# A change to a kernel

A Trainium2 kernel in raw Bass. Each change is traced through the code before it is run; then its result is given, and at the end why.

## The inputs

From the reference program:

~~~python
D_MODEL = 1024
BATCH = 1
SEQ = 256
DEPTH = 2
D_FF = 2816
N_EVEN = (DEPTH + 1) // 2
N_ODD = DEPTH // 2
N_ADA = 9
EPS = 1e-6
NEG_INF = -1e30
Q_BLOCK = 128
CONV_WIDTH = 512
CONV_GROUPS = 8
CONV_TAPS = 3
MLA_HEADS = 8
MLA_NOPE = 64
MLA_ROPE = 32
MLA_V = 64
Q_LORA = 256
KV_LORA = 128
ROPE_THETA = 10000.0
HY_IN = 3 * CONV_WIDTH + Q_LORA + KV_LORA + MLA_ROPE
HY_MIX = CONV_WIDTH + MLA_HEADS * MLA_V
NSA_HEADS = 16
NSA_KV_HEADS = 2
NSA_GROUP = NSA_HEADS // NSA_KV_HEADS
NSA_DK = 64
CMP_BLOCK = 32
CMP_STRIDE = 16
CMP_HID = 128
SLC_BLOCK = 64
N_SEL = 8
WINDOW = 512
FORCE_SCORE = 1e4
NSA_KV_W = 2 * NSA_KV_HEADS * NSA_DK
NSA_IN = NSA_HEADS * NSA_DK + 3 * NSA_KV_W + 3 * NSA_HEADS
HEAD_DIM = 64
MEM_DIM = D_MODEL // 4
MEM_HEADS = MEM_DIM // HEAD_DIM
MEM_LEN = 256
FOX_DIM = D_MODEL - MEM_DIM
FOX_HEADS = FOX_DIM // HEAD_DIM
CONV_DIM = D_MODEL - MEM_DIM
CONV_WIDTH_2 = 31
D_FF_2 = ((8 * D_MODEL // 3 + 127) // 128) * 128
N_EXPERTS = 8
TOP_K = 2
DEPTH_3 = 1
def setup_inputs(seed=0):
    out = dict(first_inputs(seed))
    for name, value in second_inputs(seed + 1).items():
        if name != "x":
            out[name + "_2"] = value
    for name, value in third_inputs(seed + 2).items():
        if name != "x":
            out[name + "_3"] = value
    return out
def setup_inputs(seed=0):
    import zlib
    import numpy as np
    out = dict(_drawn_inputs(seed))
    spreads = {}
    factors = {'hy_q_norm': 7.921,
     'hy_kv_norm': 8.0,
     'nsa_cmp_pe': 3.291,
     'nsa_gate_b': 6.179,
     'norm_mix_2': 4.004,
     'norm_mem_2': 8.0,
     'g_mq_2': 8.0,
     'g_mk_2': 8.0,
     'fox_g_q_2': 5.473,
     'fox_g_k_2': 4.301,
     'conv_b_in_2': 5.188,
     'conv_ln_g_2': 2.843,
     'conv_ln_b_2': 3.45,
     'q_norm_g_3': 5.06,
     'k_norm_g_3': 4.608,
     'norm_xattn_g_3': 6.756,
     'norm_mem_g_3': 4.302,
     'xq_norm_g_3': 7.039,
     'xk_norm_g_3': 6.845,
     'conv_b_3': 36.603,
     'norm_ffn_g_3': 3.67}
    for name, (base, spread) in spreads.items():
        noise = np.random.default_rng([zlib.crc32(name.encode()), seed]).standard_normal(out[name].shape)
        drawn = base * np.exp(spread * noise) if base else spread * noise
        out[name] = __import__('jax').numpy.asarray(drawn.astype(out[name].dtype))
    for name, factor in factors.items():
        out[name] = (out[name] * factor).astype(out[name].dtype)
    return out
~~~

## The kernel

This version passes the check below. Parts that the changes do not touch are left out, as marked.

~~~python
from contextlib import ExitStack
from itertools import zip_longest
import numpy as np
import concourse.bass as bass
from concourse import mybir
F32 = mybir.dt.float32
F32R = mybir.dt.float32r
BF16 = mybir.dt.bfloat16
I32 = mybir.dt.int32
ACT = mybir.ActivationFunctionType
ALU = mybir.AluOpType
AX = mybir.AxisListType.X
P = 128
S = 256
# ... lines 15 to 19 left out
HB = 4
# ... lines 21 to 57 left out
    half = 16
# ... lines 59 to 78 left out
    half = 32
# ... lines 80 to 84 left out
    tt = np.arange(S)
# ... lines 86 to 123 left out
class Count:
    def __init__(self, known=None):
        self.known, self.n, self.point, self.bank, self.specs, self.raws = known, {}, {}, {}, [], []
        self.place_of = {}
    def tick(self, sem, keys):
        self.n[sem] = self.n.get(sem, 0) + 1
        for k in keys:
            self.put(sem, k)
    def put(self, sem, key):
        v = self.n.get(sem, 0)
        assert self.point.setdefault((sem, key), v) == v, (sem, key)
    def at(self, sem, key):
        return 1 if self.known is None else self.known.point[(sem, key)]
# ... lines 137 to 146 left out
class Net:
    def __init__(self, nc, ctx, dram, out, count):
        self.nc, self.dram, self.out, self.count = nc, dram, out, count
        def sb(name, shape, dt=F32):
            return ctx.enter_context(nc.sbuf_tensor(name, shape, dt))
# ... lines 152 to 154 left out
        self.X = sb("X", [P, 8, S])
        self.ca = sb("ca", [P, 8])
        self.hh = sb("hh", [P, 8, S], F32R)
        self.hl = sb("hl", [P, 8, S], F32R)
        self.gain = sb("gain", [P, 2, 3, 8])
# ... lines 160 to 166 left out
        self.whi = sb("whi", [P, HB, CH], F32R)
        self.wlo = sb("wlo", [P, HB, CH], F32R)
        self.cst = sb("cst", [P, persist])
        self.sm = sb("sm", [P, ns])
        self.ones = sb("ones", [P, P])
# ... lines 172 to 174 left out
        self.mod = sb("mod", [P, 2, 72])
        self.gs = sb("gs", [P, 2, 512])
        self.gf = sb("gf", [P, 2, 512])
        self.cv = sb("cv", [P, 2, 512])
# ... lines 179 to 183 left out
        self.xbc = sb("xbc", [P, S])
        self.misc = sb("misc", [P, 64])
# ... lines 186 to 191 left out
        self.banks = [ctx.enter_context(nc.psum_tensor(f"ps{i}", [P, 512], F32))[:, :] for i in range(8)]
# ... lines 193 to 198 left out
    def V(self, *key):
        o = self.sat[key]
        return self.sm[:, o:o + WIDTH[key[0]]]
# ... lines 202 to 207 stand in the diff
        self.m_mv = [ar.take(2, 256) for _ in range(2)]
        free = self.AF.shape[1] - 8 * S
        af, ar = Arena(self.AF), Arena(self.AR)
        self.s_xm, self.s_tm = af.take(8, S), af.take(8, S)
        ar.n = af.n
        self.s_mh, self.s_ml = ar.take(8, S), ar.take(8, S)
        assert ar.n <= free
        ar = Arena(self.AR)
# ... lines 216 to 219 left out
        ar = Arena(self.AR)
# ... lines 221 to 253 left out
        ar = Arena(self.AR)
# ... lines 255 to 279 left out
        ar = Arena(self.AR)
        self.a_ml = ar.take(8, S)
        ar.n = af.n
# ... lines 283 to 287 left out
    def take(self, *shape):
        n = int(np.prod(shape))
        a = self.ap[:, self.n:self.n + n]
        self.n += n
        assert self.n <= self.ap.shape[1], self.n
        if len(shape) == 1:
            return a
        if len(shape) == 2:
            return a.rearrange("p (a b) -> p a b", a=shape[0])
        return a.rearrange("p (a b c) -> p a b c", a=shape[0], b=shape[1])
def flat2(a):
    return a.rearrange("p a b -> p (a b)")
# ... lines 300 to 305 left out
        self.off = [0, self.width[0]]
# ... lines 307 to 318 left out
    def __init__(self, key, sh, at=0, **fns):
        self.key, self.sh, self.at, self.fns = key, sh, at, fns
# ... lines 321 to 333 left out
class Side:
    own = None
    def __init__(self, net, e):
        self.N, self.e, self.count = net, e, net.count
        self.seen, self.held = {}, {}
        self.row, self.rt, self.base, self.span = {}, {}, 4, 4
        self.sq, self.sqs = 0, []
        self.acc = net.cv
        self.heats = self.heads = self.xn = self.rn = self.fences = self.chunks = self.raws = self.adan = self.splits = self.w4 = 0
    def wait_ge(self, sem, what):
        v = what if isinstance(what, int) else self.count.at(sem, what)
        if self.seen.get(sem, 0) < v:
            self.e.wait_ge(self.N.sem[sem], v)
            self.seen[sem] = v
    def up(self, *keys):
        self.count.tick(self.own, keys)
        return self.N.sem[self.own], 1
    def over(self, *keys):
        self.count.tick("o" + self.own, keys)
        return self.N.sem["o" + self.own], 1
# ... lines 354 to 356 left out
        self.seen, self.chunks, self.splits, self.xn, self.held, self.w4 = dict(place[0]), *place[1:4], dict(place[4]), place[5]
    def here(self):
        return self.count.n.get(self.own, 0)
    def mark(self, key):
        self.count.put(self.own, key)
    def ps(self, key):
        return self.N.banks[self.count.bank[key]]
# ... lines 364 to 370 left out
        N = self.N
# ... lines 372 to 381 left out
    def take_row(self, key):
        self.row[key] = self.rn
        self.rn += 1
        return self.row[key] % 4
# ... lines 386 to 393 left out
    def network(self):
# ... lines 395 to 416 left out
        self.ffn("ff3", 0, conv=True)
        self.finish_all()
FIRST = (("ff", 0, 0), "n")
# ... lines 420 to 425 stand in the diff
    if which[0] == "mod":
        _, l, j = which
        return net.gain[:, l, j, :], net.mod[:, l, 24 * j:24 * j + 8]
    return net.V(*which[1:]), None
class Pe(Side):
    own = "mm"
    def mm(self, out, l, r, start, stop, skip=False):
        if skip:
            return self.e.matmul(out, l, r, start=start, stop=stop, skip_group_check=True)
        return self.e.matmul(out, l, r, start=start, stop=stop)
    def mm3(self, out, lh, ll, rh, rl, start, stop, skip=False):
        self.mm(out, lh, rh, start, False, skip)
        self.mm(out, lh, rl, False, False, skip)
        return self.mm(out, ll, rh, False, stop, skip)
# ... lines 440 to 442 left out
    def take(self, key, bank=None):
        if bank is None:
            bank = self.base + self.w4 % self.span
            self.w4 += 1
        before = self.held.get(bank)
        for sem in self.count.freed_by(before):
            self.wait_ge(sem, ("free", before))
        self.held[bank] = key
        self.count.bank[key] = bank
        return self.N.banks[bank]
    def chunk(self, spec):
        i = self.chunks
        self.chunks += 1
        if len(self.count.specs) <= i:
            self.count.specs.append(spec)
        self.wait_ge("lo", i + 1)
        b = i % HB
        return i, self.N.whi[:, b, :], self.N.wlo[:, b, :]
# ... lines 461 to 469 left out
    fresh = None
    def start(self):
        self.wait_ge("dve", "ones")
        self.wait_ge("act", "warm")
    def stat(self, key, tiles, inds=None):
# ... lines 475 to 478 left out
    def stat_part(self, key, tiles, part, inds=None, first=0):
        n, b = len(tiles), self.ps((key, "ss"))
        for k in part:
            self.wait_ge("act", (key, "sq", k))
# ... lines 483 to 492 left out
        if part[-1] == n - 1:
            i.then_inc(*self.up((key, "ss")))
# ... lines 495 to 497 left out
        self.stat_part(key, tiles, (4, 5), first=4)
        self.wait_ge("dve", (key, "four"))
        self.stat_part(key, tiles, (0,), first=4)
        self.stat_part(key, tiles, (6, 7), first=4)
    def wide_sum(self, key, weights, tiles):
        b = self.take((key, "ss"))
        self.wait_ge("act", (key, "sq", 1))
        for k, x in enumerate(tiles):
            t = self.mm(b[:, 0:x.shape[-1]], weights, x, k == 0, k == len(tiles) - 1)
        t.then_inc(*self.up((key, "ss")))
    def spread(self, key, bank=None, ready=("dve", "rstd")):
        st = self.N.st[:, self.row[key] % 4, :]
        b = self.take((key, "bc"), bank)
        self.wait_ge(ready[0], (key, ready[1]))
        for tb in range(2):
            t = self.mm(b[:, tb * P:(tb + 1) * P], st[:, tb:tb + 1].to_broadcast([P, P]), self.N.ident, True, True)
        t.then_inc(*self.up((key, "bc"), ("stfree", self.row[key])))
# ... lines 515 to 533 left out
    def warm(self, n):
        b = self.take(("warm", self.heats), self.base + self.w4 % self.span)
        self.heats += 1
        w = self.N.warm
        for _ in range(n):
# ... lines 539 to 544 stand in the diff
        self.spread(key)
        self.heat(8)
        self.fresh = key
    def scale(self, key, X, which):
        pass
    def final_norm(self):
        N = self.N
        st = N.st[:, self.row["final"] % 4, :]
        b = self.take(("fox", "bc"))
        self.wait_ge("dve", ("final", "rstd"))
        for tb in range(2):
            t = self.mm(b[:, tb * P:(tb + 1) * P], st[:, tb:tb + 1].to_broadcast([P, P]), N.ident, True, True)
        t.then_inc(*self.up(("fox", "bc")))
        self.heat(6)
        self.fresh = "fox"
        self.new_x()
    def final_spread(self):
        N = self.N
        st = N.st[:, self.row["final"] % 4, :]
        b = self.take(("final", "bc"))
        self.wait_ge("dve", ("final", "rstd0"))
        for tb in range(2):
            t = self.mm(b[:, tb * P:(tb + 1) * P], st[:, 2 + tb:3 + tb].to_broadcast([P, P]), N.ident, True, True)
        t.then_inc(*self.up(("final", "bc"), ("stfree", self.row["final"])))
    def wide(self, keys, specs, h):
        N = self.N
        cs = [self.chunk(s) for s in specs]
        bs = [self.take(k) for k in keys]
        for k in range(8):
            self.ready(h, k)
            for key, (i, whi, wlo), b in zip(keys, cs, bs):
                for j in range(2):
                    o = k * S + j * P
                    t = self.mm3(b[:, j * S:(j + 1) * S], whi[:, o:o + P], wlo[:, o:o + P], N.hh[:, k, :], N.hl[:, k, :],
# ... lines 579 to 589 stand in the diff
            for k in range(nk):
                self.ready(h, k)
                for j in range(nj):
# ... lines 593 to 613 left out
    def lin(self, *a, **kw):
        for _ in self.lin_steps(*a, **kw):
            pass
    def nat_steps(self, key, spec, h, nk=8, wid=256, off=0, chunk=None, hh=None, hl=None):
        N = self.N
        i, whi, wlo = chunk or self.chunk(spec)
        hh, hl = N.hh if hh is None else hh, N.hl if hl is None else hl
        for tb in range(2):
# ... lines 622 to 639 left out
    def down_steps(self, key, f, nf, spec, hh, hl, ready, cuts=(3,)):
        i, whi, wlo = self.chunk(spec)
        tiles = [self.N.T[:, k, :] for k in range(8)]
        for j in range(8):
# ... lines 644 to 646 left out
            for k in range(2):
                o = k * 1024 + j * P
                if j == 0:
                    ready(k)
                t = self.mm3(ps, whi[:, o:o + P], wlo[:, o:o + P], hh[:, k, :], hl[:, k, :],
                             f == 0 and k == 0 and j % 2 == 0, f == nf - 1 and k == 1, skip=True)
# ... lines 653 to 659 stand in the diff
                if NEXT[key] == "final" and j in (5, 6):
                    self.stat_part(NEXT[key], tiles, (2 * j - 10, 2 * j - 9))
# ... lines 662 to 668 stand in the diff
                self.stat_part(NEXT[key], tiles, (0,))
            self.stat_part(NEXT[key], tiles, range(4, 8))
        yield
# ... lines 672 to 674 left out
    def out_steps(self, key, name, h, i, cuts=(3,)):
        return self.down_steps(key, i, 4, [(0, name, (0,), i * 256, 2, (0, 1024))], self.N.hh[:, 2 * i:2 * i + 2, :],
                               self.N.hl[:, 2 * i:2 * i + 2, :], lambda k: self.wait_ge("dve", (h, "h", 2 * i + k)), cuts)
    def out_proj(self, key, name, h, coef=None, parts=range(4)):
# ... lines 679 to 688 left out
    def ada_sums(self, g):
        N = self.N
        b = self.take(("ada", g))
        self.wait_ge("dve", ("acc", g))
# ... lines 693 to 708 left out
    def ffn(self, key, side, coef=None, conv=False):
        N = self.N
        self.fence()
        ga, gb, dn = self.ffn_specs(key)
# ... lines 713 to 724 stand in the diff
            self.ada(g, 0)
            self.ada(g, 1)
        for f in range(NF):
# ... lines 728 to 739 left out
    def attend(self, parts, fill=None, late={}, order=None):
        N = self.N
        if fill is None:
            self.fence()
        sb, tb, ob = ((4, 5), (6, 7), (0, 1)) if fill is None else ((6, 7), (5, 5), (4, 4))
# ... lines 745 to 805 left out
    def to_T(self, key, nat, c0, n, h, k0, parts, bank=None):
# ... lines 807 to 816 left out
        N = self.N
# ... lines 818 to 838 left out
        for off, n in ((1024, "qr"), (0, "qn0"), (512, "qn1")):
# ... lines 840 to 876 left out
        self.base, self.acc = 0, N.gs
# ... lines 878 to 880 left out
        self.base, self.acc = 4, N.cv
# ... lines 882 to 886 left out
        N = self.N
# ... lines 888 to 893 left out
        def lin(n, i=0):
            if n == "q":
                return self.lin_steps(("nsa", n, i), [(0, name, (0,), 0, 8, (i * 256, 256))], "nsa")
            base = {"kc0": 1024, "kc1": 1152, "ks": 1280, "kw": 1536}[n]
            return self.lin_steps(("nsa", n), [(0, name, (0,), 0, 8, dup(base))], "nsa")
# ... lines 899 to 963 left out
        def turned(g, bank=None):
# ... lines 965 to 1028 left out
        sq = self.N.gs[:, self.sq % 2, :]
# ... lines 1030 to 1055 left out
        N = self.N
# ... lines 1057 to 1062 left out
        N = self.N
        self.base, self.span = 0, 7
        self.adan = 4
        halves = ((N.s_mh, N.s_ml), (N.s_mh2, N.s_ml2))
# ... lines 1067 to 1111 left out
        N = self.N
# ... lines 1113 to 1120 left out
        N = self.N
        self.fence()
        name = "fox_w_in_2"
        def lin(n, i):
            base = {"q": i * 256, "k": 768 + i * 256, "mq": 2316}[n]
            return self.lin_steps(("fox", n, i), [(0, name, (0,), 0, 8, (base, 256))], "fox")
        def val(i):
            return self.nat_steps(("fox", "v", i), [(0, name, (0,), 0, 8, (1536 + i * 256, 256))], "fox")
        i, whi, wlo = self.chunk([(0, name, (0,), 0, 8, (2304, 12))])
# ... lines 1130 to 1141 left out
        for tb in range(2):
# ... lines 1143 to 1196 left out
        def turned(i, bank=None):
# ... lines 1198 to 1216 left out
        N = self.N
# ... lines 1218 to 1220 left out
        def lin(n, i):
            self.lin(("cv", n, i), [(0, name, (0,), 0, 8, ({"g": 768, "a": 0}[n] + i * 256, 256))], "cv")
# ... lines 1223 to 1270 left out
        N = self.N
# ... lines 1272 to 1302 left out
    def second(self, ex):
        N = self.N
        Sel, SelF = N.o_Sel, N.o_Sel.bitcast(F32)
        G = N.moes[:, 6, :].rearrange("p (t e) -> p t e", t=2)
# ... lines 1307 to 1318 left out
        for tb in range(2):
            self.tr(N.banks[2][:, tb * P:(tb + 1) * P], SelF[:, tb, :])
        for tb in range(2):
# ... lines 1322 to 1357 left out
    def gather(self, ex):
        N = self.N
        Sel, SelF = N.e_Sel, N.e_Sel.bitcast(F32)
        G = N.moes[:, 6, :].rearrange("p (t e) -> p t e", t=2)
# ... lines 1362 to 1381 left out
        N = self.N
        SelT = N.e_SelT[ex % 4]
        nf = 14
# ... lines 1385 to 1453 left out
        N = self.N
# ... lines 1455 to 1462 left out
        def lin(n, i):
            base = {"q": 512, "k": 1024}[n] + i * 256
            return self.lin_steps(("moba", n, i), [(0, name, (0,), 0, 8, (base, 256))], "moba")
# ... lines 1466 to 1546 left out
        N = self.N
        self.fence()
        def lin(n, i):
            if n == "q":
                return self.lin_steps(("x3", n, i), [(0, "w_xq_3", (0,), 0, 8, (i * 256, 256))], "x3")
            return self.lin_steps(("x3", n, i), [(0, "w_xkv_3", (0,), 0, 8, (i * 256, 256))], "mem3", hh=N.a_mh, hl=N.a_ml)
# ... lines 1553 to 1558 left out
        spread = self.spread
# ... lines 1560 to 1625 left out
class Act(Side):
    own = "act"
    def act(self, out, in_, f, *keys, **kw):
        self.e.activation(out, in_, f, **kw).then_inc(*self.up(*keys))
    def split_to(self, i):
        N = self.N
        while self.splits <= min(i, len(self.count.specs) - 1):
# ... lines 1633 to 1635 left out
            if c >= HB:
                self.wait_ge("mm", ("chunk", c - HB))
                self.wait_ge("lo", c - HB + 1)
# ... lines 1639 to 1641 left out
            self.e.activation(N.whi[:, c % HB, :], N.ring[:, c % RING, :], ACT.Copy).then_inc(N.sem["hi"], 1)
            self.count.tick("hi", ())
    def chunk(self):
        self.split_to(self.chunks + HB - 1)
        self.chunks += 1
    def ready_x(self, k):
        if self.xn == 0:
            self.wait_ge("ld_x", 16)
        else:
            self.wait_ge("dve", ("x", self.xn, k))
    def start(self):
        N = self.N
        self.wait_ge("dve", "ones")
# ... lines 1655 to 1658 left out
        self.loaded = self.here()
    def tables(self):
        N = self.N
# ... lines 1662 to 1664 left out
    loaded = 0
    def squares(self, key, X, n, ready, T):
        if n == 8:
            if self.loaded:
                self.wait_ge("act", self.loaded)
# ... lines 1670 to 1676 left out
    def root(self, key, div, G=1, func=ACT.Sqrt):
        N = self.N
        st = N.st[:, self.take_row(key), 0:2 * G]
        if self.row[key] >= 4:
            self.wait_ge("mm", ("stfree", self.row[key] - 4))
        self.wait_ge("mm", (key, "ss"))
        ss = self.sums(key, G)
        if G > 1:
            st = st.rearrange("p (a b) -> p a b", b=2)
        if func == ACT.Sqrt:
            self.act(st, ss, ACT.Sqrt, (key, "sqrt"), ("free", (key, "ss")), scale=1.0 / div, bias=N.C("eps"))
        else:
            self.act(st, ss, func, (key, "sqrt"), ("free", (key, "ss")), scale=1.0 / div)
    def sums(self, key, G=1):
        b = self.ps((key, "ss"))
# ... lines 1692 to 1694 left out
    def wide_root(self, key, div, out):
        self.wait_ge("mm", (key, "ss"))
        self.act(out, self.ps((key, "ss"))[:, 0:out.shape[-1]], ACT.Sqrt, (key, "sqrt"), ("free", (key, "ss")), scale=1.0 / div,
                 bias=self.N.C("eps"))
# ... lines 1699 to 1705 left out
    def halves(self, key, T, hh, n, shift=None):
        for k in range(n):
            self.wait_ge("dve", (key, "n", k))
            if shift is None:
                self.act(hh[:, k, :], T[:, k, :], ACT.Copy, (key, "hi", k))
            else:
                self.act(hh[:, k, :], T[:, k, :], ACT.Identity, (key, "hi", k), bias=shift[:, k:k + 1])
# ... lines 1713 to 1718 stand in the diff
            self.scale(key, X, which, n, T)
    def scale(self, key, X, which, n=8, T=None):
        N = self.N
# ... lines 1722 to 1727 stand in the diff
        st = N.st[:, self.take_row("final"), :]
        if self.row["final"] >= 4:
            self.wait_ge("mm", ("stfree", self.row["final"] - 4))
        self.wait_ge("mm", ("final", "ss"))
        ss = self.ps(("final", "ss"))[:, 0:4].rearrange("p (t c) -> p c t", c=2)
        self.act(st[:, 0:2], ss[:, 1, :], ACT.Sqrt, ("final", "sqrt"), scale=1.0 / 1024, bias=N.C("eps2"))
        self.act(st[:, 2:4], ss[:, 0, :], ACT.Sqrt, ("final", "sqrt0"), ("free", ("final", "ss")), scale=1.0 / 1024,
                 bias=N.C("eps"))
        self.new_x()
    def copy_out(self, key, dst, n=2, scale=None, done=None):
        self.wait_ge("mm", key)
        kw = {} if scale is None else {"scale": scale}
        self.act(flat2(dst[:, 0:n, :]), self.ps(key)[:, 0:n * S], ACT.Copy, done or key, ("free", key), **kw)
    def copy_halves(self, key, dst, dst2):
        half = self.N.C("half")
        self.wait_ge("mm", key)
        ps, n = self.ps(key), 2 // len(dst2)
        self.act(flat2(dst), ps, ACT.Copy, scale=half[:, 0:1])
# ... lines 1746 to 1748 left out
    def copy_nat(self, key, dst, wid=256, scale=None):
        for tb in range(2):
            self.wait_ge("mm", (key, tb))
            kw = {} if scale is None else {"scale": scale[:, tb:tb + 1]}
            self.act(dst(tb), self.ps((key, tb))[:, 0:wid], ACT.Copy, (*key, tb), ("free", (key, tb)), **kw)
# ... lines 1754 to 1757 left out
    def ffn(self, key, side, coef=None, conv=False):
        N = self.N
        f = self.fence()
# ... lines 1761 to 1768 stand in the diff
                return
            if f >= 2:
                self.wait_ge("dve", (key, "gf", f - 2))
            self.act(N.gs[:, f % 2, :], self.ps((key, "a", f)), ACT.Silu, (key, "s", f), ("free", (key, "a", f)))
# ... lines 1773 to 1780 stand in the diff
                self.act(N.gs[:, f % 2, :], N.cv[:, 0, :], ACT.Silu, (key, "s", f))
            self.wait_ge("dve", (key, "gf", f))
            if f >= 3:
                self.wait_ge("mm", (key, "dn", f - 3))
            self.act(flat2(N.f_gh[:, f % 3, :, :]), N.gf[:, f % 2, :], ACT.Copy, (key, "gh", f))
# ... lines 1786 to 1789 left out
        for f in range(NF):
            if f + 2 < NF:
                up_a(f + 2)
                up_b(f + 2)
            self.chunk()
# ... lines 1795 to 1802 stand in the diff
            if half == "a":
                self.wait_ge("act", (key, "s", f - 1))
# ... lines 1805 to 1811 stand in the diff
            self.chunk()
        self.new_x()
    def attend(self, parts, fill=None, late={}, order=None):
        N = self.N
# ... lines 1816 to 1820 left out
        for n, (p, i) in enumerate(in_order(parts, order)):
            b, sh, key = self.ps((p.key, "s", i)), p.sh, p.key
            nm, sums = N.att[:, 0, p.at + i, :], N.att[:, 1, p.at + i, :]
            for qb in range(2):
# ... lines 1825 to 1828 left out
                self.act(N.cv[:, n % 2, o], b[:, o], ACT.Exp, *([(key, "p", i), ("free", (key, "s", i))] if qb else []),
                         bias=nm[:, qb:qb + 1], accum_out=sums[:, qb:qb + 1])
# ... lines 1831 to 1838 left out
        N = self.N
# ... lines 1840 to 1844 left out
        N = self.N
# ... lines 1846 to 1904 left out
        N = self.N
# ... lines 1906 to 1911 left out
        def lin(n, i=0):
            if n == "q":
                self.copy_out(("nsa", n, i), N.n_q[:, 2 * i:2 * i + 2, :], scale=0.125)
            else:
                d, d2 = {"ks": (N.n_ks, N.n_ks2), "kw": (N.n_kw, N.n_kw2)}[n]
                self.copy_halves(("nsa", n), d, [flat2(d2)])
# ... lines 1918 to 2003 left out
        N = self.N
# ... lines 2005 to 2055 left out
        N = self.N
# ... lines 2057 to 2066 left out
        self.act(N.xbc[:, :], self.ps(("final", "bc"))[:, 0:S], ACT.Copy, ("final", "xb"), ("free", ("final", "bc")))
# ... lines 2068 to 2070 left out
        self.act(y, y, ACT.Exp, scale=-1.0)
        self.wait_ge("act", self.here())
        self.act(y, y, ACT.Ln, ("fox", "ln"), bias=N.ones[:, 0:1])
        def lin(n, i):
            d = {"q": N.x_q, "k": N.x_k, "mq": N.x_mq}[n][:, 2 * i:2 * i + 2, :]
            self.copy_out(("fox", n, i), d)
            key = "fm" if n == "mq" else f"f{n}{i}"
            m = FOX_NORMS.index(key)
            if m >= 3:
                self.wait_ge("dve", (FOX_NORMS[m - 3], "h", 1))
            self.wait_ge("act", ("fox", n, i))
            self.act(N.x_sq[key], flat2(d), ACT.Square, (key, "sq", 0), (key, "sq", 1))
# ... lines 2083 to 2146 left out
        N = self.N
# ... lines 2148 to 2179 left out
        def rest():
            for n in range(3):
                diags(12)
                yield
            diags(len(DIAGONAL))
            for j in (4, 5):
                tapped(j, "conv")
        def tapped(j, name):
            self.wait_ge("mm", ("cv", "taps", j))
            self.act(N.c_acc[:, j, :], self.ps(("cv", "tap", j))[:, 0:S], ACT.Identity, ("cv", name, j),
                     ("free", ("cv", "tap", j)), bias=N.V("conv_dw_b_2", 0)[:, j:j + 1])
# ... lines 2191 to 2204 left out
        N = self.N
# ... lines 2206 to 2222 left out
        N = self.N
# ... lines 2224 to 2256 left out
        src = self.ps((ex, "ze", g, 0)).rearrange("p (a e b) -> p e a b", a=2, e=2)
# ... lines 2258 to 2269 left out
        N = self.N
        nf = 14
        def up(ex, f):
            self.chunk()
            self.chunk()
            self.wait_ge("mm", (ex, "up", f))
            if f >= 2 or ex:
                self.wait_ge("dve", (ex, "gf", f - 2) if f >= 2 else (ex - 1, "gf", nf - 2 + f))
            self.act(N.gs[:, f % 2, 0:256], self.ps((ex, "up", f))[:, 0:256], ACT.Silu, (ex, "s", f))
# ... lines 2279 to 2308 left out
        N = self.N
# ... lines 2310 to 2314 left out
        def lin(n, i):
            d = {"q": N.t_q, "k": N.t_k}[n][:, 2 * i:2 * i + 2, :]
            self.copy_out(("moba", n, i), d)
            self.pair_squares(f"mb{n}{i}", d, "act", ("moba", n, i))
# ... lines 2319 to 2384 left out
        N = self.N
# ... lines 2386 to 2389 left out
        def lin(n, i):
            d = {"q": N.a_q, "k": N.a_k}[n][:, 2 * i:2 * i + 2, :]
            self.copy_out(("x3", n, i), d)
            self.pair_squares(f"{n}{i}", d, "act", ("x3", n, i))
# ... lines 2394 to 2452 left out
class Dve(Side):
    own = "dve"
    def tt(self, out, a, b, op, *keys):
        self.e.tensor_tensor(out, a, b, op).then_inc(*self.up(*keys))
# ... lines 2457 to 2461 left out
    def stt(self, out, a, s, b, op0, op1, *keys):
        self.e.scalar_tensor_tensor(out=out, in0=a, scalar=s, in1=b, op0=op0, op1=op1).then_inc(*self.up(*keys))
    def cp(self, out, a, *keys):
        self.e.tensor_copy(out, a).then_inc(*self.up(*keys))
# ... lines 2466 to 2469 left out
    def split_to(self, i):
        N = self.N
        while self.splits <= min(i, len(self.count.specs) - 1):
            c = self.splits
            self.splits += 1
            self.wait_ge("hi", c + 1)
            if 2 <= c < HB:
                for r in (2 * c + 4, 2 * c + 5):
                    self.wait_ge(self.count.raw_user(r), ("raw", r))
            self.e.tensor_tensor(N.wlo[:, c % HB, :], N.ring[:, c % RING, :], N.whi[:, c % HB, :].bitcast(F32),
                                 ALU.subtract).then_inc(N.sem["lo"], 1)
            self.count.tick("lo", ())
    def chunk(self):
        self.split_to(self.chunks + HB - 1)
        self.chunks += 1
    def start(self):
        self.e.memset(self.N.ones[:, :], 1.0).then_inc(*self.up("ones"))
# ... lines 2487 to 2490 left out
    def rinv(self, key, G=1):
# ... lines 2492 to 2494 left out
    def lower(self, key, T, hl, hh, tiles, shift=None):
# ... lines 2496 to 2502 left out
    def scaled_rows(self, key, out, X, gain, n, keys):
        self.wait_ge("mm", (key, "bc"))
        b = self.ps((key, "bc"))[:, 0:S]
        for k in range(n):
            self.stt(out[:, k, :], X[:, k, :], gain[:, k:k + 1], b, ALU.mult, ALU.mult, keys(k),
# ... lines 2508 to 2525 stand in the diff
        N = self.N
        row = self.take_row("final")
        self.wait_ge("act", ("final", "sqrt"))
        self.rec(N.st[:, row, 0:2], N.st[:, row, 0:2], ("final", "rstd"))
        self.new_x()
    def final_scale(self, tiles):
        N = self.N
        g = N.V("final_g")
        self.wait_ge("act", ("final", "xb"))
# ... lines 2535 to 2539 left out
    def ada_quarter(self, g, q):
        N = self.N
# ... lines 2542 to 2546 left out
        for k in range(2):
            col, w = c[:, k * 512:(k + 1) * 512], N.ca[:, 2 * q + k:2 * q + k + 1]
# ... lines 2549 to 2554 left out
    def ada_sums(self, g):
        N = self.N
        l, j = divmod(g, 18)
        m = slice(4 * j, 4 * j + 4)
        part = j // 2
        self.wait_ge("mm", ("ada", g))
        cols = N.mod[:, l, m]
        if g in DIRECT:
# ... lines 2563 to 2566 left out
            self.e.tensor_reduce(out=cols, in_=diag, axis=AX, op=ALU.add).then_inc(*self.up())
# ... lines 2568 to 2578 left out
        self.e.tensor_reduce(out=cols, in_=turned, axis=AX, op=ALU.add).then_inc(*self.up(("free", ("ada", g))))
# ... lines 2580 to 2584 left out
        N = self.N
        self.wait_ge("dve", self.here())
        mm = N.mod[:, l, part * 8:part * 8 + 8]
        if part % 3 == 1:
            self.stt(N.gain[:, l, part // 3, :], mm, 1.0, N.V("norm_g", l, part // 3), ALU.add, ALU.mult)
        elif part in (2, 8):
            self.ts(mm, mm, 0.5, None, ALU.mult, None)
        self.mark(("part", l, part))
    def finish(self, key, coef):
        N = self.N
# ... lines 2595 to 2600 stand in the diff
            keys = [("x", self.xn, j)] + ([("free", (key, "acc", j // 2))] if j % 2 else [])
            if coef is None:
                self.tt(x, x, ps, ALU.add, *keys)
# ... lines 2604 to 2611 stand in the diff
            self.wait_ge("act", (key, "sq", k + 1))
            self.tt(T[:, k, :], T[:, k, :], T[:, k + 1, :], ALU.add)
        self.wait_ge("dve", self.here())
        self.tt(T[:, 0, :], T[:, 0, :], T[:, 2, :], ALU.add, (key, "four"))
    def ffn(self, key, side, coef=None, conv=False):
        N = self.N
        f = self.fence()
# ... lines 2619 to 2630 stand in the diff
            self.wait_ge("mm", (key, "b", f))
            if f >= 2:
                self.wait_ge("act", (key, "gh", f - 2))
# ... lines 2634 to 2640 left out
            self.wait_ge("act", (key, "gh", f))
# ... lines 2642 to 2662 left out
            for q in qs:
                if q % 4 == 3:
                    self.ada_sums(first + q // 4)
# ... lines 2666 to 2682 stand in the diff
        self.finish(key, coef)
    def attend(self, parts, fill=None, late={}, order=None):
        N = self.N
# ... lines 2686 to 2735 left out
        N = self.N
# ... lines 2737 to 2744 left out
        N = self.N
# ... lines 2746 to 2752 left out
        N = self.N
# ... lines 2754 to 2821 left out
            self.tt(ang, self.ps(key)[:, 0:S], N.h_Sn, ALU.mult, ("free", key))
# ... lines 2823 to 2863 left out
        self.acc = N.gs
        self.attend([Heads("hyat", HYBRID, done=self.put_nat(0, 64, 4))], conv_side())
        self.acc = N.cv
# ... lines 2867 to 2874 left out
        N = self.N
# ... lines 2876 to 3045 left out
    def half_gain(self, col, k, s=1.0):
# ... lines 3047 to 3055 left out
        N = self.N
# ... lines 3057 to 3092 left out
        b, gain, shift = self.ps((FIRST, "bc"))[:, 0:S], *gain_of(N, ("mod", 0, 0))
# ... lines 3094 to 3110 left out
        N = self.N
# ... lines 3112 to 3131 left out
        for tb in range(2):
# ... lines 3133 to 3203 left out
        N = self.N
# ... lines 3205 to 3255 left out
        def rest():
            for _ in range(4):
                run(20)
                yield
# ... lines 3260 to 3284 left out
        N = self.N
# ... lines 3286 to 3295 left out
        bc = lambda a: a.unsqueeze(2).to_broadcast([P, 2, 8])
# ... lines 3297 to 3316 left out
        e2, ga = N.misc[:, 30:32], N.misc[:, 32:34]
# ... lines 3318 to 3324 left out
            self.tt(lo, self.ps(key).rearrange("p (t a) -> p t a", t=2), hi.bitcast(F32), ALU.subtract, ("free", key))
# ... lines 3326 to 3351 left out
        N = self.N
# ... lines 3353 to 3361 left out
        N = self.N
        RK, M = [N.moes[:, i, :].rearrange("p (t e) -> p t e", t=2) for i in (5, 7)]
        self.wait_ge("dve", ("moe", "zn"))
        for tb in range(2):
# ... lines 3366 to 3385 left out
        src = self.ps((ex, "ze", g, 1)).rearrange("p (a e b) -> p e a b", a=2, e=2)
# ... lines 3387 to 3405 left out
        def up(ex, f):
            self.chunk()
            self.chunk()
            self.wait_ge("act", (ex, "s", f))
            if f >= 2 or ex:
                self.wait_ge("mm", (ex, "turn", f - 2) if f >= 2 else (ex - 1, "turn", nf - 2 + f))
            self.tt(N.gf[:, f % 2, 0:256], N.gs[:, f % 2, 0:256], self.ps((ex, "up", f))[:, 256:512], ALU.mult, (ex, "gf", f),
                    ("free", (ex, "up", f)))
# ... lines 3414 to 3724 left out
    def chunk(self, i):
        self.e.dma_start(self.N.ring[:, i % RING, :], self.N.dram["w"][i]).then_inc(self.N.sem[f"land{i % RING}"], 16)
# ... lines 3727 to 3814 left out
~~~

## The check

Each version is built for the chip and then run in the instruction-level simulator with its race detector on. The run must end, and the outputs must be finite and agree with the reference within bounds. A version can fail by a data race, a semaphore race, a deadlock, NaN or inf, wrong values, a read of memory that it has not written, or a refusal by the build. The simulator fills memory that was never written with NaN and refuses most reads of bytes that still belong to an earlier tile. The race detector takes semaphore waits and drains, with what follows from them, as order. Queue order serves between TensorE's matmuls and transposes, except in the row-tile case below; on another engine it does not order a compute instruction's write after an earlier compute instruction's read, whatever the distance. It also counts as data races, when nothing orders them, two engines on one PSUM bank and 32-partition quadrant, reads included; two matmuls from different row tiles of one tiling mode into one bank and quadrant; and two Pool instructions in which different Q7 cores both read or both write the same 16 partitions, the cores being counted from each operand's start partition. A wait on an engine's compute instruction covers its earlier compute instructions. Most reads of SBUF or PSUM bytes last written under another tensor's name are refused, padding included.

## Change 1, to the kernel above

~~~diff
--- before.py
+++ after.py
@@ -202,6 +202,8 @@
     def lay(self):
         ar = Arena(self.AR)
         self.f_gh, self.f_gl = ar.take(3, 2, S), ar.take(3, 2, S)
+        self.uh, self.ul = ar.take(8, UP), ar.take(8, UP)
+        assert ar.n <= self.AF.shape[1] - 8 * S
         ar = Arena(self.AF)
         ar.n = self.AF.shape[1] - 8 * S
         self.m_mk = [ar.take(2, S) for _ in range(2)]
@@ -420,6 +422,9 @@
 HEAD = [(g, q) for d, p in ((2, 3), (1, 0)) for q in range(4) for g in (d, p)]
 DIRECT = (3, 0)
 CONV_ORDER = (4, 5, 0, 1, 2, 3)
+EARLY = {(("ff", 0, 1), "n"): ("mod", 0, 2), (("ff", 1, 0), "n"): ("mod", 1, 0), (("ff", 1, 1), "n"): ("mod", 1, 2),
+         "n_ffn2": ("V", "norm_ffn_2", 0), "n_ffn3": ("V", "norm_ffn_g_3", 0)}
+UP = 264
 NEXT = {("ff", 0, 0): "hy", "hyout": (("ff", 0, 1), "n"), ("ff", 0, 1): (("ff", 1, 0), "n"), ("ff", 1, 0): "nsa",
         "nsaout": (("ff", 1, 1), "n"), ("ff", 1, 1): "final", "foxout": "n_ffn2", "ff2": "cv", "cvout": "moe", "x3out": "n_ffn3"}
 def gain_of(net, which):
@@ -539,6 +544,8 @@
             self.mm(b[:, 0:S], w[:, :], w[:, :].unsqueeze(1).to_broadcast([P, 2, P]), True, True)
     def norm(self, key, X, which, n=8, T=None):
         T = self.N.T if T is None else T
+        if key in EARLY:
+            return
         if key not in self.row:
             self.stat(key, [T[:, k, :] for k in range(n)])
         self.warm(5)
@@ -579,11 +586,36 @@
                                  k == 0 and j == 0, k == 7, skip=True)
                 if k == 7:
                     t.then_inc(*self.up(key, ("chunk", i)))
-    def lin_steps(self, key, spec, h, nk=8, nj=2, off=0, chunk=None, hh=None, hl=None):
+    def wide_early(self, keys, specs, h, sums=True, banks=(None, None)):
+        N = self.N
+        n = S + 2 if EARLY[h][0] == "mod" else S
+        cs = [self.chunk(s) for s in specs]
+        bs = [[self.take((*key, j), banks[j]) for j in range(2)] for key in keys]
+        for k in range(8):
+            self.wait_ge("dve", (h, "u", k))
+            for key, (i, whi, wlo), b in zip(keys, cs, bs):
+                for j in range(2):
+                    o = k * S + j * P
+                    t = self.mm3(b[j][:, 0:n], whi[:, o:o + P], wlo[:, o:o + P], N.uh[:, k, 0:n], N.ul[:, k, 0:n],
+                                 k == 0, k == 7)
+                if k == 7:
+                    t.then_inc(*self.up(key, ("chunk", i)))
+            if sums and k == 3:
+                self.take_row(h)
+                b = self.take((h, "ss"), 0)
+                self.wait_ge("dve", (h, "sum"))
+                for x in range(2):
+                    for tb in range(2):
+                        t = self.mm(b[:, tb * P:(tb + 1) * P], N.T[:, x, tb * P:(tb + 1) * P], N.ones[:, :],
+                                    x == 0 and tb == 0, x == 1, skip=True)
+                t.then_inc(*self.up((h, "ss")))
+            if sums and k == 4:
+                self.spread(h, 1)
+    def lin_steps(self, key, spec, h, nk=8, nj=2, off=0, chunk=None, hh=None, hl=None, bank=None):
         N = self.N
         i, whi, wlo = chunk or self.chunk(spec)
         hh, hl = N.hh if hh is None else hh, N.hl if hl is None else hl
-        b = self.take(key)
+        b = self.take(key, bank)
         wid = nj * P
         if self.fresh == h:
             self.fresh = None
@@ -653,7 +685,7 @@
             if j % 2 == 1:
                 keys = [(key, "acc", j // 2)] if f == nf - 1 else []
                 t.then_inc(*self.up(*keys))
-            if f == nf - 1 and key in NEXT:
+            if f == nf - 1 and key in NEXT and NEXT[key] not in EARLY:
                 if j == 5:
                     self.take_row(NEXT[key])
                     self.take((NEXT[key], "ss"))
@@ -662,7 +694,7 @@
             if j in cuts:
                 yield
         self.chunk_done()
-        if f == nf - 1 and key in NEXT:
+        if f == nf - 1 and key in NEXT and NEXT[key] not in EARLY:
             if NEXT[key] != "final":
                 self.warm(6)
                 self.wait_ge("dve", (NEXT[key], "four"))
@@ -713,12 +745,18 @@
         h = {"ff2": "n_ffn2", "ff3": "n_ffn3"}.get(key, (key, "n"))
         def up_a(f):
             self.lin((key, "a", f), ga(f), h)
-        def up_b(f):
-            self.lin((key, "b", f), gb(f), h)
-        self.wide([(key, "a", 0), (key, "b", 0)], [ga(0), gb(0)], h)
-        self.fresh = None
-        up_a(1)
-        up_b(1)
+        def up_b(f, bank=None):
+            self.lin((key, "b", f), gb(f), h, bank=bank)
+        if h in EARLY:
+            self.wide_early([(key, "a", 0), (key, "b", 0)], [ga(0), gb(0)], h)
+            self.wide_early([(key, "a", 1)], [ga(1)], h, False, (2, 3))
+            self.fresh = h
+            up_b(1, 0)
+        else:
+            self.wide([(key, "a", 0), (key, "b", 0)], [ga(0), gb(0)], h)
+            self.fresh = None
+            up_a(1)
+            up_b(1)
         first = self.adan
         self.adan += side
         for g in range(first, self.adan):
@@ -1713,6 +1751,9 @@
     def norm(self, key, X, which, n=8, ready=None, T=None):
         N = self.N
         T = N.T if T is None else T
+        if key in EARLY:
+            self.early(key, which)
+            return
         self.squares(key, X, n, ready or self.ready_x, T)
         self.root(key, n * P)
         if which is not None:
@@ -1722,6 +1763,27 @@
         if which[0] == "mod":
             self.wait_ge("dve", ("part", which[1], 3 * which[2]))
         self.halves(key, N.T if T is None else T, N.hh, n, gain_of(N, which)[1])
+    def early(self, key, which):
+        N = self.N
+        gain, shift = gain_of(N, which)
+        if self.loaded:
+            self.wait_ge("act", self.loaded)
+        self.act(N.misc[:, 62:63], N.ones[:, 0:1], ACT.Sqrt)
+        self.loaded = self.here()
+        if shift is not None:
+            self.wait_ge("dve", ("part", which[1], 3 * which[2] + 1))
+        for k in range(0, 8, 2):
+            for j in (k, k + 1):
+                self.ready_x(j)
+                self.act(N.uh[:, j, 0:S], N.X[:, j, :], ACT.Copy, (key, "uhi", j), scale=gain[:, j:j + 1])
+            if k == 0 and shift is not None:
+                self.act(N.uh[:, :, S:S + 2], shift.unsqueeze(2).to_broadcast([P, 8, 2]), ACT.Copy, (key, "ush"))
+            self.act(N.T[:, k:k + 2, :], N.X[:, k:k + 2, :], ACT.Square, (key, "sq", k), (key, "sq", k + 1))
+        self.split_to(self.chunks + HB - 1)
+        self.root(key, 1024)
+        self.wait_ge("mm", (key, "bc"))
+        self.act(N.xbc[:, :], self.ps((key, "bc"))[:, 0:S], ACT.Copy, (key, "xb"), ("free", (key, "bc")))
+        self.halves(key, N.T, N.hh, 8, shift)
     def final_norm(self):
         N = self.N
         self.squares("final", N.X, 8, self.ready_x, N.T)
@@ -1761,8 +1823,22 @@
         self.wait_ge("mm", f)
         self.wait_ge("dve", f)
         self.wait_ge("act", f)
+        h = {"ff2": "n_ffn2", "ff3": "n_ffn3"}.get(key, (key, "n"))
+        shifted = h in EARLY and EARLY[h][0] == "mod"
         def up_a(f):
             self.chunk()
+            if f < 2 and h in EARLY:
+                self.wait_ge("dve", (key, "sa", f))
+                if conv:
+                    self.conv3(key, "a", f, N.cv[:, 0, :], N.gf[:, f, :])
+                elif shifted:
+                    for j in range(2):
+                        w, c = slice(j * S, (j + 1) * S), 48 + 2 * f + j
+                        self.act(N.gs[:, f, w], N.gf[:, f, w], ACT.Silu, *([(key, "s", f)] if j else []),
+                                 bias=N.misc[:, c:c + 1])
+                else:
+                    self.act(N.gs[:, f, :], N.gf[:, f, :], ACT.Silu, (key, "s", f))
+                return
             self.wait_ge("mm", (key, "a", f))
             if conv:
                 self.conv3(key, "a", f, N.cv[:, 0, :])
@@ -1773,8 +1849,12 @@
         def up_b(f):
             self.chunk()
             if conv:
-                self.wait_ge("mm", (key, "b", f))
-                self.conv3(key, "b", f, N.cv[:, 1, :])
+                if f == 0 and h in EARLY:
+                    self.wait_ge("dve", (key, "sb", 0))
+                    self.conv3(key, "b", f, N.cv[:, 1, :], flat2(N.T[:, 0:2, :]))
+                else:
+                    self.wait_ge("mm", (key, "b", f))
+                    self.conv3(key, "b", f, N.cv[:, 1, :])
                 self.wait_ge("dve", (key, "cva", f))
                 if f >= 2:
                     self.wait_ge("dve", (key, "gf", f - 2))
@@ -1795,8 +1875,9 @@
         if coef:
             self.need_mod(*coef)
         self.new_x()
-    def conv3(self, key, half, f, acc):
-        N = self.N
+    def conv3(self, key, half, f, acc, src=None):
+        N = self.N
+        src = self.ps((key, half, f)) if src is None else src
         s = 0 if half == "a" else 1
         c = [(N.V("conv_w_3", 0, i) if i < 3 else N.V("conv_b_3", 0))[:, s * 22 + 2 * f:s * 22 + 2 * f + 2] for i in range(4)]
         if f >= 1:
@@ -1805,7 +1886,7 @@
             else:
                 self.wait_ge("dve", (key, "gf", f - 1))
         for j in range(2):
-            self.act(acc[:, j * S:(j + 1) * S], self.ps((key, half, f))[:, j * S:(j + 1) * S], ACT.Identity,
+            self.act(acc[:, j * S:(j + 1) * S], src[:, j * S:(j + 1) * S], ACT.Identity,
                      (key, "c" + half, f, j), scale=c[2][:, j:j + 1], bias=c[3][:, j:j + 1])
     def out_proj(self, key, name, h, coef=None):
         for i in range(4):
@@ -2508,18 +2589,24 @@
                      *([("free", (key, "bc"))] if k == n - 1 else []))
     def norm(self, key, X, which, n=8):
         self.rinv(key)
+        if key in EARLY:
+            self.split_to(self.chunks + HB - 1)
         self.scale(key, X, which, n)
     def scale(self, key, X, which, n=8, gain=None):
         N = self.N
         gain, shift = gain_of(N, which) if gain is None else (gain, None)
         if which and which[0] == "mod":
             self.wait_ge("dve", ("part", which[1], 3 * which[2] + 1))
-        self.wait_ge("mm", (key, "bc"))
-        b = self.ps((key, "bc"))[:, 0:S]
+        if key in EARLY:
+            self.wait_ge("act", (key, "xb"))
+            b = N.xbc[:, :]
+        else:
+            self.wait_ge("mm", (key, "bc"))
+            b = self.ps((key, "bc"))[:, 0:S]
         for k in range(n + 2):
             if k < n:
                 self.stt(N.T[:, k, :], X[:, k, :], gain[:, k:k + 1], b, ALU.mult, ALU.mult, (key, "n", k),
-                         *([("free", (key, "bc"))] if k == n - 1 else []))
+                         *([("free", (key, "bc"))] if k == n - 1 and key not in EARLY else []))
             if k >= 2:
                 self.lower(key, N.T, N.hl, N.hh, (k - 2,), shift)
     def final_norm(self):
@@ -2595,6 +2682,7 @@
         if coef:
             self.wait_ge("dve", ("part", *coef))
         self.new_x()
+        early = NEXT.get(key) in EARLY and NEXT[key]
         for j in range(8):
             self.wait_ge("mm", (key, "acc", j // 2))
             ps, x = N.banks[j // 2][:, (j % 2) * S:(j % 2 + 1) * S], N.X[:, j, :]
@@ -2604,8 +2692,37 @@
             else:
                 c = 8 * coef[1] + j
                 self.stt(x, ps, N.mod[:, coef[0], c:c + 1], x, ALU.mult, ALU.add, *keys)
-            if j == 5 and NEXT.get(key, "final") != "final":
+            if early:
+                self.early_after(early, j)
+            elif j == 5 and NEXT.get(key, "final") != "final":
                 self.four_squares(NEXT[key])
+    def early_after(self, key, j):
+        N = self.N
+        gain, shift = gain_of(N, EARLY[key])
+        def rest(k):
+            if k == 0 and shift is not None:
+                self.wait_ge("act", (key, "ush"))
+                self.tt(N.ul[:, :, S:S + 2], shift.unsqueeze(2).to_broadcast([P, 8, 2]), N.uh[:, :, S:S + 2].bitcast(F32),
+                        ALU.subtract)
+            self.wait_ge("act", (key, "uhi", k))
+            self.stt(N.ul[:, k, 0:S], N.X[:, k, :], gain[:, k:k + 1], N.uh[:, k, 0:S].bitcast(F32), ALU.mult, ALU.subtract,
+                     (key, "u", k))
+        def fold(a, b, *keys):
+            self.tt(N.T[:, a:a + 2, :], N.T[:, a:a + 2, :], N.T[:, b:b + 2, :], ALU.add, *keys)
+        for k in {1: (0,), 3: (1,), 5: (2, 3)}.get(j, ()):
+            rest(k)
+        if j == 7:
+            self.wait_ge("act", (key, "sq", 3))
+            fold(0, 2)
+            rest(4)
+            rest(5)
+            self.wait_ge("act", (key, "sq", 7))
+            fold(4, 6)
+            self.wait_ge("dve", self.here())
+            fold(0, 4, (key, "sum"))
+            self.split_to(self.chunks + 2)
+            rest(6)
+            rest(7)
     def four_squares(self, key):
         T = self.N.T
         for k in (0, 2):
@@ -2619,12 +2736,46 @@
         self.wait_ge("mm", f)
         self.wait_ge("act", f)
         self.wait_ge("dve", f)
+        h = {"ff2": "n_ffn2", "ff3": "n_ffn3"}.get(key, (key, "n"))
+        shifted = h in EARLY and EARLY[h][0] == "mod"
+        def times_rows(half, f, dst, col):
+            self.wait_ge("mm", (key, half, f))
+            self.wait_ge("act", (h, "xb"))
+            for j in range(2):
+                b = self.ps((key, half, f, j))
+                if shifted:
+                    self.cp(N.misc[:, col + j:col + j + 1], b[:, S:S + 1])
+                self.tt(dst[:, j * S:(j + 1) * S], b[:, 0:S], N.xbc[:, :], ALU.mult, ("free", (key, half, f, j)),
+                        *([(key, "s" + half, f)] if j else []))
         def up_a(f):
             self.chunk()
+            if f < 2 and h in EARLY:
+                times_rows("a", f, N.gf[:, f, :], 48 + 2 * f)
+                if conv:
+                    self.conv3(key, "a", f, N.cv[:, 0, :], N.gf[:, f, :])
+                return
             if conv:
                 self.conv3(key, "a", f, N.cv[:, 0, :])
         def up_b(f):
             self.chunk()
+            if f == 0 and h in EARLY:
+                b = flat2(N.T[:, 0:2, :])
+                times_rows("b", f, b, 52)
+                if conv:
+                    self.conv3(key, "b", f, N.cv[:, 1, :], b)
+                self.wait_ge("act", (key, "s", f))
+                self.wait_ge("dve", self.here())
+                if shifted:
+                    for j in range(2):
+                        w = slice(j * S, (j + 1) * S)
+                        self.stt(N.gf[:, 0, w], b[:, w], N.misc[:, 52 + j:53 + j], N.gs[:, 0, w], ALU.add, ALU.mult,
+                                 *([(key, "gf", f)] if j else []))
+                else:
+                    self.tt(N.gf[:, 0, :], N.gs[:, 0, :], N.cv[:, 1, :] if conv else b, ALU.mult, (key, "gf", f))
+                self.wait_ge("act", (key, "gh", f))
+                self.tt(flat2(N.f_gl[:, 0, :, :]), N.gf[:, 0, :], flat2(N.f_gh[:, 0, :, :]).bitcast(F32),
+                        ALU.subtract, (key, "g", f))
+                return
             if conv:
                 self.conv3(key, "b", f, N.cv[:, 1, :])
             self.wait_ge("act", (key, "s", f))
@@ -2666,17 +2817,19 @@
         if coef:
             self.need_mod(*coef)
         self.finish(key, coef)
-    def conv3(self, key, half, f, acc):
-        N = self.N
+    def conv3(self, key, half, f, acc, src=None):
+        N = self.N
+        own = [("free", (key, half, f))] if src is None else []
+        src = self.ps((key, half, f)) if src is None else src
         s = 0 if half == "a" else 1
         c = [N.V("conv_w_3", 0, i)[:, s * 22 + 2 * f:s * 22 + 2 * f + 2] for i in range(2)]
         for j in range(2):
-            a, p = acc[:, j * S:(j + 1) * S], self.ps((key, half, f))[:, j * S:(j + 1) * S]
+            a, p = acc[:, j * S:(j + 1) * S], src[:, j * S:(j + 1) * S]
             self.wait_ge("act", (key, "c" + half, f, 1))
             self.stt(a[:, 1:S], p[:, 0:S - 1], c[1][:, j:j + 1], a[:, 1:S], ALU.mult, ALU.add)
             self.wait_ge("dve", self.here())
             self.stt(a[:, 2:S], p[:, 0:S - 2], c[0][:, j:j + 1], a[:, 2:S], ALU.mult, ALU.add,
-                     *([(key, "cv" + half, f), ("free", (key, half, f))] if j else []))
+                     *([(key, "cv" + half, f), *own] if j else []))
     def out_proj(self, key, name, h, coef=None):
         for i in range(4):
             self.chunk()
~~~

### Trace

1. Hunks in order.
- `lay`: `uh`, `ul` ([8, 264], F32R) after `f_gh`, `f_gl` in AR, with a bound.
- Constants: `EARLY` (five norm keys), `UP = 264`.
- Pe `norm` returns at once for EARLY keys.
- Pe `wide_early`: banks 4..7, sum in bank 0, spread in bank 1. `lin_steps` gains `bank`.
- `down_steps` drops the square sums for EARLY targets.
- Pe `ffn`: a0, b0, then a1 in banks 2 and 3, b1 in bank 0.
- Act `norm`/`early`: `uh`, squares in T, root, `xbc`, halves.
- Act `ffn`/`conv3`: SBUF sources for f < 2, bias from `misc` 48..51.
- Dve `norm`/`scale` take `xbc`; `finish` calls `early_after`.
- Dve `ffn`/`conv3`: `times_rows`, special f = 0 path.

2. Space. `f_gh` and `f_gl` take 2·3·2·256 = 3072 elements; `uh` and `ul` take 2·8·264 = 4224, ending at 7296. The tail kept for memory keys and values is 8·S = 2048, and the assert keeps 7296 below it. AF's size is left out. `uh` does not overlap `f_gh`/`f_gl`, so the last down projection of an ffn can still read those while Act fills `uh`. After an out projection PE reads `N.hh`, not AR.

3. Does Act overwrite AR bytes still being read by a mixer? Its first `uh` write follows `self.ready_x(j)`, a Dve wait on ("x", xn, 0). Dve reached that after `self.wait_ge("mm", (key, "acc", j // 2))`, and those products need the mixer's finished output. The wait chain orders the printed reads.

4. Run `finish` by hand against `early`. j=0 makes x0; j=1 makes x1, then `rest(0)` needs ("ush") and ("uhi", 0). Act does uhi 0, uhi 1, ush, squares 0,1, needing only x0, x1 and the mod part. j=3: `rest(1)`. j=5: `rest(2)`, `rest(3)`, where uhi 3 needs x3. j=7: squares 3, fold, uhi 4 and 5, squares 7, fold, and all x exist by then. No circular wait among these.

5. Could the mod part deadlock? Act waits for ("part", l, 3j+1) while Dve in `finish` waits for Act. It would hang if Dve made that part after `finish`. The printed Dve `norm`, `rinv` and `scale` make none; the old `scale` already waited for it right afterwards. The ada schedule in `network` and the ffn side counts are partly left out, so this is not established fully, but no printed line makes a part in that gap.

6. Sum. `fold(0, 2)` and `fold(4, 6)`, then `self.wait_ge("dve", self.here())`, then `fold(0, 4)`: T0 holds squares 0+2+4+6 and T1 1+3+5+7. All eight are counted. PE uses x=0,1. In bank 0 the start flag is only on x=0, tb=0; tb=1 finds clear bits and overwrites, x=1 adds. The Trainium skill's PSUM page states that one first matmul clears the bank's bits, and later groups then overwrite on disjoint columns; the order here obeys it. `Act.sums` is left out, so which columns it reads is not visible.

7. Banks. Four `take` calls of one `wide_early` use 4..7. Bank 0's `take` waits for ("free", acc 0), set by Dve at j=1; bank 1 likewise at j=3; banks 2, 3 at j=5 and j=7. ss is freed by Act `root`, so b1 may have bank 0; bc by the `xbc` copy. a1's two banks and a0/b0's four are freed in `times_rows` under the same keys `(key, half, f, j)`. The next a2, b2 find w4 back at a multiple of four. No two engines meet on a bank.

8. Widths. A product covers 258 columns, 1032 bytes, inside a 2 KiB bank. Columns 256 and 257 are written by the ush activation and its `ul` counterpart before ("u", 0); columns 258..263 are never read. With no shift n is 256. PE waits only for Dve "u" k, but that Dve instruction waited for Act uhi k, and u0 comes after the ush wait.

9. Progress of PE. k=3 waits for "sum" after issuing k=3, whose u3 came at j=5. k=4's spread waits for rstd; Dve reaches `rinv` after `rest(7)`, needing no further PE work except ss, already issued. Act root waits ss, then bc. Splits: Act `split_to(chunks+3)` needs the last down chunk, done before. After an out projection, Dve's `split_to(chunks + 2)` was already covered by its last `chunk()`. Its `norm` split waits for that Act split, which precedes `root`. b1's chunk then has its low half. Progress holds.

10. T reuse. Dve `scale` overwrites T after ("xb"), which follows bc, which follows the sum matmuls on PE. The f=0 b tile writes T[0:2] after the `ffn` fences on act and dve, which follow halves and lower. PE no longer reads T in that ffn's opening.

11. f = 0 in a shifted ffn. `cp` puts W·shift into misc 48, 49; `tt` makes gf[0] = product · `xbc`; "sa" ticks after. Act Silu waits "sa" 0 and uses that bias: rstd·W(gx)+W·shift, the right value. Then b in T[0:2], misc 52, 53; Dve waits ("s", 0) and its own count, then `(b + misc) * gs`. Overwriting gf[0] is safe since Act's read is covered by ("s", 0). gh 0 then g 0. f = 1: a from gf[1], b1 from normalized `hh`, the old path. Other uses of `misc` 48..53 are left out.

12. f = 0, 1 in the conv ffn. Act conv3 reads gf[f] after "sa"; Dve conv3 waits ("ca", f, 1), which implies "sa", so its own read of gf is ordered. cv[0] for f=1 is rewritten after ("gf", 0) by `if f >= 1`. `own` is empty, so no double free. Silu waits for "cva", then Dve writes gf[0] after ("s", 0). Scaling by `xbc` before the taps is required, and it is done.

13. Operands. Each `times_rows` has one PSUM input and `xbc`; `stt` scalars are [P, 1]; `uh` bitcasts to F32 as `whi` does. `xbc` is next rewritten only after later x waits. `take_row` stays once per norm on PE, Act and Dve.

14. Forecast: no printed line fails. The riskiest new access is PE's early use of banks 0..3 beside `finish`, closed by the ("free", before) waits in `take`. Residual risk sits in the hidden `sums`, the `misc` columns and the ada schedule.

Verdict before the run: it passes the check (chance of passing: 79 in 100).

### Result

The version passed the check. It also gave the right result on a Trainium2 chip.

## Why change 1 passed

A near version failed with a data race:

~~~text
PsumBankConflict: PSUM bank conflict (core 0): Activation READ(ps1) and the earlier DVE READ(ps1) both use PSUM bank 1, partitions 0-31, and nothing orders them: the earlier instruction is DVE instruction #407 and engine Activation is only synchronized with DVE instructions through #403.
[cut]
~~~

From that version to this one:

~~~diff
--- before.py
+++ after.py
@@ -2598,10 +2598,14 @@
         if which and which[0] == "mod":
             self.wait_ge("dve", ("part", which[1], 3 * which[2] + 1))
-        self.wait_ge("mm", (key, "bc"))
-        b = self.ps((key, "bc"))[:, 0:S]
+        if key in EARLY:
+            self.wait_ge("act", (key, "xb"))
+            b = N.xbc[:, :]
+        else:
+            self.wait_ge("mm", (key, "bc"))
+            b = self.ps((key, "bc"))[:, 0:S]
         for k in range(n + 2):
             if k < n:
                 self.stt(N.T[:, k, :], X[:, k, :], gain[:, k:k + 1], b, ALU.mult, ALU.mult, (key, "n", k),
-                         *([("free", (key, "bc"))] if k == n - 1 else []))
+                         *([("free", (key, "bc"))] if k == n - 1 and key not in EARLY else []))
             if k >= 2:
                 self.lower(key, N.T, N.hl, N.hh, (k - 2,), shift)
~~~

PE's `wide_early` spreads the reciprocal roots with `self.spread(h, 1)`, so the broadcast lies in bank 1. Act copies it with `self.act(N.xbc[:, :], self.ps((key, "bc"))[:, 0:S], ACT.Copy, ...)`.

In `scale`, Dve needs the same values for all eight tiles. The version that passed has Dve wait for `(key, "xb")` and then read `N.xbc`, which is in SBUF. Act is thus the only reader of that broadcast in bank 1. `("free", (key, "bc"))` comes from its copy alone, because Dve's update now carries `key not in EARLY`.

The near version kept `self.wait_ge("mm", (key, "bc"))` and `self.ps((key, "bc"))` in Dve's `scale`. Both engines then waited only for PE and read bank 1 with no order between them. The message gives Activation READ(ps1) against DVE instruction #407, with Activation synchronized only through #403. It does not name the source lines; the pair is likely the `xbc` copy and a `scalar_tensor_tensor` of `scale`.

The deciding rule is in the check's statement and the message, and the Trainium skill's PSUM page agrees: two engines on one bank and quadrant collide, reads included. In the kernel before the change, the printed `scale` lines read the bank on Dve, and the Act `norm` lines shown contain no copy of it.

The trace in hindsight. The forecast was right. Step 7 decided it, with bc freed by "the `xbc` copy" and "No two engines meet on a bank". It did not set Act's read of bank 1 beside Dve's `scale`, though steps 1 and 10 have `scale` take `xbc` and run after `("xb")`; step 14 named the accumulator banks as the riskiest place.

Step 12 names the wrong wait in "cv[0] for f=1 is rewritten after ("gf", 0) by `if f >= 1`": for `half == "a"`, `conv3` waits for `("act", (key, "s", f - 1))`, so `("s", 0)`; the `gf` wait is the `else` branch, for `cv[1]`. The order itself holds: Act's `up_b(0)`, which makes `("s", 0)` and so comes before `up_a(1)`, also waits for `("gf", 0)`.

Step 7 also says w4 is "back at a multiple of four"; the printed lines show only that it advanced by four.

Steps 2, 5, 6 and 11 left doubts on hidden lines; the pass settles them for the checked run.

To carry over. When a change adds a second engine's copy of a PSUM broadcast, check every other reader of that bank: two reads by different engines on one bank and 32-partition quadrant conflict when nothing orders them; here Dve waits for Act's copy and takes the one in SBUF.
